# A change to a kernel

A Trainium2 kernel in raw Bass. Each change is traced through the code before it is run; then its result is given, and at the end why.

## The inputs

From the reference program:

~~~python
D_MODEL = 1024
BATCH = 1
SEQ = 512
DEPTH = 1
DEC_BATCH = 1
DEC_SEQ = 64
PAST_LEN = 1024
CHUNK = 64
D_MIX = D_MODEL
D_POOL = D_MIX // 2
POOL_WINDOWS = (2, 4, 8, 16)
N_POOL_GROUPS = len(POOL_WINDOWS)
POOL_GROUP_W = D_POOL // N_POOL_GROUPS
POOL_HIST = max(POOL_WINDOWS) - 1
D_FOX = D_MIX - D_POOL
FOX_HEADS = 8
FOX_HEAD_DIM = D_FOX // FOX_HEADS
Q_BLOCK = 128
N_MEM = 256
MEM_HEADS = 4
MEM_HEAD_DIM = D_MODEL // MEM_HEADS
D_FF = ((8 * D_MODEL // 3 + 127) // 128) * 128
CONV_W = 3
D_IN = D_POOL + 3 * D_FOX + FOX_HEADS
FORGET_BIAS = 3.0
EPS = 1e-6
kernel_name = 'hybrid_pool_fox_stream_encoder_step'
_drawn_inputs = setup_inputs
def setup_inputs(seed: int = 0) -> dict:
    key = jax.random.key(seed)
    ks = jax.random.split(key, 32)
    f32 = jnp.float32
    nrm = lambda k, shape, s: jax.random.normal(k, shape, f32) * s
    inp = {
        'x_prompt': nrm(ks[0], (BATCH, SEQ, D_MODEL), 1.0),
        'x_sample': nrm(ks[1], (DEC_BATCH, DEC_SEQ, D_MODEL), 1.0),
        'cache_fox_k': nrm(ks[2], (DEPTH, DEC_BATCH, PAST_LEN, FOX_HEADS, FOX_HEAD_DIM), 1.0),
        'cache_fox_v': nrm(ks[3], (DEPTH, DEC_BATCH, PAST_LEN, FOX_HEADS, FOX_HEAD_DIM), 1.0),
        'cache_fox_logf': jax.nn.log_sigmoid(FORGET_BIAS + nrm(ks[4], (DEPTH, DEC_BATCH, PAST_LEN, FOX_HEADS), 1.0)),
        'state_pool': nrm(ks[5], (DEPTH, DEC_BATCH, POOL_HIST, D_POOL), 1.0),
        'state_ffn_conv': nrm(ks[6], (DEPTH, DEC_BATCH, CONV_W - 1, D_FF), 1.0),
        'cache_mem_k': nrm(ks[7], (DEPTH, DEC_BATCH, N_MEM, MEM_HEADS, MEM_HEAD_DIM), 1.0),
        'cache_mem_v': nrm(ks[8], (DEPTH, DEC_BATCH, N_MEM, MEM_HEADS, MEM_HEAD_DIM), 1.0),
        'mem_prompt': nrm(ks[9], (BATCH, N_MEM, D_MODEL), 1.0),
        'g_mix': 1.0 + nrm(ks[10], (DEPTH, D_MODEL), 0.05),
        'w_in': nrm(ks[11], (DEPTH, D_MODEL, D_IN), D_MODEL ** -0.5),
        'b_f': FORGET_BIAS + nrm(ks[12], (DEPTH, FOX_HEADS), 0.5),
        'w_pool': nrm(ks[13], (DEPTH, N_POOL_GROUPS, POOL_GROUP_W, POOL_GROUP_W), POOL_GROUP_W ** -0.5),
        'pool_scale': 1.0 + nrm(ks[14], (DEPTH, D_POOL), 0.1),
        'w_o': nrm(ks[15], (DEPTH, D_MIX, D_MODEL), D_MIX ** -0.5),
        'g_xq': 1.0 + nrm(ks[16], (DEPTH, D_MODEL), 0.05),
        'g_mkv': 1.0 + nrm(ks[17], (DEPTH, D_MODEL), 0.05),
        'w_mq': nrm(ks[18], (DEPTH, D_MODEL, D_MODEL), D_MODEL ** -0.5),
        'w_mk': nrm(ks[19], (DEPTH, D_MODEL, D_MODEL), D_MODEL ** -0.5),
        'w_mv': nrm(ks[20], (DEPTH, D_MODEL, D_MODEL), D_MODEL ** -0.5),
        'w_mo': nrm(ks[21], (DEPTH, D_MODEL, D_MODEL), D_MODEL ** -0.5),
        'g_ffn': 1.0 + nrm(ks[22], (DEPTH, D_MODEL), 0.05),
        'w_up': nrm(ks[23], (DEPTH, D_MODEL, 2 * D_FF), D_MODEL ** -0.5),
        'conv_w': nrm(ks[24], (DEPTH, CONV_W, D_FF), CONV_W ** -0.5),
        'conv_b': nrm(ks[25], (DEPTH, D_FF), 0.01),
        'w_down': nrm(ks[26], (DEPTH, D_FF, D_MODEL), D_FF ** -0.5),
        'g_final': 1.0 + nrm(ks[27], (D_MODEL,), 0.05),
    }
    return inp
def setup_inputs(seed=0):
    import zlib
    import numpy as np
    out = dict(_drawn_inputs(seed))
    spreads = {}
    factors = {'cache_fox_logf': 3.535, 'g_xq': 8.0, 'conv_b': 8.0}
    for name, (base, spread) in spreads.items():
        noise = np.random.default_rng([zlib.crc32(name.encode()), seed]).standard_normal(out[name].shape)
        drawn = base * np.exp(spread * noise) if base else spread * noise
        out[name] = __import__('jax').numpy.asarray(drawn.astype(out[name].dtype))
    for name, factor in factors.items():
        out[name] = (out[name] * factor).astype(out[name].dtype)
    return out
~~~

## The kernel

This version passes the check below. Parts that the changes do not touch are left out, as marked.

~~~python
from contextlib import ExitStack
import concourse.bass as bass
from concourse import mybir
from concourse.alu_op_type import AluOpType as ALU
ACT = mybir.ActivationFunctionType
F32 = mybir.dt.float32
F32R = mybir.dt.float32r
X = mybir.AxisListType.X
P = 128
EPS = 1e-6
MASKED = -1e30
DMA_SCRATCH = 3072
class Tally:
    def __init__(self, sem):
        self.sem, self.now = sem, 0
# ... lines 16 to 18 left out
def build(nc, a, o):
    TP, D = a["x_prompt"].shape[1:]
    TS = a["x_sample"].shape[1]
    T = TP + TS
    H = T // 2
    KT = D // P
    PAST, HEADS, DH = a["cache_fox_k"].shape[2:]
    DFOX = HEADS * DH
    PAIRS = HEADS // 2
# ... lines 28 to 33 left out
    NT = TP // P
    CT = PAST // P
    KEYS = PAST + TS
# ... lines 37 to 42 left out
    W_V, W_QK, W_U, W_O, W_MK, W_MV, W_MQ, W_MO = 0, 4, 12, 16, 24, 32, 40, 48
    A_QK, A_U, A_O, A_MQ, A_MO = 0, 8, 16, 24, 32
    W_UP, W_DOWN, A_UP, A_DOWN = [], [], [], []
    w_all, a_all = 56, 40
    for _, nf in CHUNKS:
        W_UP.append(w_all)
        W_DOWN.append(w_all + 2 * nf)
        A_UP.append(a_all)
        A_DOWN.append(a_all + 2 * nf)
        w_all += 2 * nf + KT
        a_all += 2 * nf + KT
    GATE_LO = 32
    ENTRIES, LAG = 2 * NT + 3, 3
    N_ENTRIES = PAIRS * ENTRIES
    def turn_step(g):
        return g + LAG
    KEY_TURNS = (3, 7)
# ... lines 60 to 68 stand in the diff
        UNITS += [3, 3, 2, 2, 3, 4, 4, 3, 2, 3, 3]
    assert sum(UNITS) == 16 * 2 * PAIRS
    UNIT_AT = [sum(UNITS[:s]) for s in range(len(UNITS) + 1)]
    def fill_units(s):
        return range(UNIT_AT[s], UNIT_AT[s + 1]) if s < len(UNITS) else ()
    def halves_after(s):
        return [u // KT for u in fill_units(s - 1) if u % KT == KT - 1] if s >= 1 else []
    LAST_FILL = {N_ENTRIES - 1 + i: [2 * i, 2 * i + 1] for i in range(KT // 2)}
    decay_p_dram = nc.dram_tensor("decay_prompt", (HEADS, TP), F32, kind="Internal").ap()
    x_dram = nc.dram_tensor("x_by_feature", (P, KT * T), F32, kind="Internal").ap()
    decay_s_dram = nc.dram_tensor("decay_sample", (HEADS, KEYS), F32, kind="Internal").ap()
    ctx = ExitStack()
    with ctx:
        slab_bytes = (nc.sbuf_bytes_remaining - 96) // 32 * 32
# ... lines 83 to 115 left out
        logf = place("logf", [HEADS, T])
# ... lines 117 to 129 left out
        fox_stat = place("fox_stat", [P, N_ENTRIES, 4])
# ... lines 131 to 139 left out
        k_new = place("k_new", [P, PAIRS, T])
# ... lines 141 to 156 left out
        v_out = place("v_out", [P, NT + 1, DFOX])
# ... lines 158 to 163 left out
        ones_row = place("ones_row", [HEADS, KEYS])
        cum_p = place("cum_p", [HEADS, TP])
# ... lines 166 to 262 left out
        def sem(name):
            return ctx.enter_context(nc.semaphore(name))
# ... lines 265 to 276 left out
        x_kept, x_saved = sem("x_kept"), sem("x_saved")
# ... lines 278 to 286 left out
        v_copied, v_free = sem("v_copied"), sem("v_free")
# ... lines 288 to 290 left out
        cum_ready, cum_stored, cum_stored_s = sem("cum_ready"), sem("cum_stored"), sem("cum_stored_s")
# ... lines 292 to 304 left out
        wp_landed, wp_hi_ready, wp_ready = sem("wp_landed"), sem("wp_hi_ready"), sem("wp_ready")
# ... lines 306 to 313 left out
        mem_stat_act, mem_stat_dve = sem("mem_stat_act"), sem("mem_stat_dve")
        kv_out, kv_hi = sem("kv_out"), sem("kv_hi")
        kv_lo, values_lo_by_gpsimd = sem("kv_lo"), sem("values_lo_by_gpsimd")
        ck_landed, cv_landed = sem("ck_landed"), sem("cv_landed")
        mk_turned, mk_hi_done, mk_ready = sem("mk_turned"), sem("mk_hi_done"), sem("mk_ready")
        mq_hi = sem("mq_hi")
        ms_done, ms_max, ms_exp, ms_prob = sem("ms_done"), sem("ms_max"), sem("ms_exp"), sem("ms_prob")
        mt_done, mt_hi, mt_ready = sem("mt_done"), sem("mt_hi"), sem("mt_ready")
        mo_done, mo_hi, mo_ready = sem("mo_done"), sem("mo_hi"), sem("mo_ready")
        mo_sample_low, mo_sample_ready = sem("mo_sample_low"), sem("mo_sample_ready")
        conv_second, mq_ready = sem("conv_second"), sem("mq_ready")
        gate_ready, conv_first, conv_ready, silu_ready = sem("gate_ready"), sem("conv_first"), sem("conv_ready"), sem("silu_ready")
        hidden_ready, hidden_hi = sem("hidden_ready"), sem("hidden_hi")
        hidden_free = sem("hidden_free")
# ... lines 328 to 334 stand in the diff
            return acc[:, :, 0:H]
        def by_half(x):
            return x.rearrange("p (h t) -> p h t", h=2)
        def three(mm, out, w, x, first, last):
            mm(out, w[0], x[0], start=first, stop=False)
            mm(out, w[0], x[1], start=False, stop=False)
            return mm(out, w[1], x[0], start=False, stop=last)
        def project(slot, x_hi, x_lo, acc, feature_tiles, total, ready=None, late=1, first=0, last=None):
            last = total - 1 if last is None else last
            for k in feature_tiles:
                if ready is not None and k == total - late:
                    nc.tensor.wait_ge(*ready)
                c = slice(k * P, k * P + P)
                for w, x in ((w_hi, x_hi), (w_hi, x_lo), (w_lo, x_hi)):
# ... lines 349 to 372 left out
        def scaled_minus(out, x, scale, hi):
            return nc.vector.scalar_tensor_tensor(out, x, scale, hi, ALU.mult, ALU.subtract)
# ... lines 375 to 382 left out
            j, e = divmod(g, ENTRIES)
            return j * (2 * NT + 1) + min(e, 2 * NT) + 1
        def prompt_slot(g):
            j, e = divmod(g, ENTRIES)
            return (j * 2 * NT + e) % 4
        def prompt_entry_before(g, back):
            j, e = divmod(g, ENTRIES)
            p = j * 2 * NT + e - back
            return None if p < 0 else p // (2 * NT) * ENTRIES + p % (2 * NT)
        def last_prob_turn(t):
            for b in range(t - 2, -1, -2):
                if TURNS[b][0] == "P":
                    return TURNS[b][1]
            return None
# ... lines 397 to 405 stand in the diff
        def values_of(s):
            return [g for g in (s - LAG - 2, s - LAG - 1) if 0 <= g < N_ENTRIES and turn_step(g) + 1 == s]
        def ends_output(g):
            return g % ENTRIES in (1, 3, 5, 7, ENTRIES - 1)
        def tiles_of(g):
            return (g,) if g % ENTRIES == ENTRIES - 1 else (g - 1, g)
        def ended_before(s, back):
            for g in (s - LAG - back - 1, s - LAG - back):
                if 0 <= g < N_ENTRIES and ends_output(g) and turn_step(g) + back == s:
                    return g
            return None
        OUTPUTS = 5
        def second_head(q, acc):
            at_p = Q_AT[1]
            return [(q[:, at_p:at_p + H], acc[:, 0, 0:H]), (q[:, at_p + H:at_p + TP], acc[:, 1, 0:TP - H]),
                    (q[:, T:T + TS], acc[:, 1, TP - H:H])]
        def half_task(i):
            n, half = W_QK + 2 + i // 2, i % 2
            return n, half, (n - W_QK) // 2, (n - W_QK) % 2
        def query_pieces(q, acc, half):
            at_p = Q_AT[1] + half * H
            first = [(q[0:DH, half * H:half * H + H], acc[0:DH, half, 0:H])]
            if half == 0:
                return first + [(q[DH:P, at_p:at_p + H], acc[DH:P, 0, 0:H])]
            return first + [(q[DH:P, at_p:at_p + TP - H], acc[DH:P, 1, 0:TP - H]), (q[DH:P, T:T + TS], acc[DH:P, 1, TP - H:H])]
        def hi_slots(x):
            return x[..., 1, :]
        def lo_slots(x):
            return x[..., 0, :]
        def by_head(x):
            return x.rearrange("p (h d) -> p h d", d=DH)
        def output_of(g):
            j, e = divmod(g, ENTRIES)
            n = OUTPUTS * j + min(e // 2, OUTPUTS - 1)
            return n, OB[:, n % 2]
# ... lines 441 to 450 stand in the diff
                 + [("m", q) for q in range(4)])
        MEMORY_TURNS = len(MISCS) - 4
        U_ORDER = [3, 2, 1, 0]
        sample_min = sem("sample_min")
        w_in = a["w_in"][0]
        cols_k = "(k p) c -> p k c"
        def turn_shape(e):
            if e < 2 * NT:
                return P, (e % NT + 1) * P
            return (P, 4 * P) if e < ENTRIES - 1 else (TS, P)
        def output_after(s):
            g = ended_before(s, 2)
            return None if g is None else (output_of(g)[0], g)
        def pair_after(s):
# ... lines 465 to 518 left out
        def _(sp):
            sp.dma_start(rows_in[0:KT, 0, :], a["g_mix"][0].rearrange("(k p) -> k p", p=P)).then_inc(g_mix_landed, 16)
            v_cols = slice(DPOOL + 2 * DFOX, DPOOL + 3 * DFOX)
            for t in range(NT + 1):
                x = a["x_prompt"][0, t * P:t * P + P, :] if t < NT else a["x_sample"][0]
                sp.dma_start(x_tok[0:x.shape[0], t, :], x).then_inc(x_landed[t], 16)
                if t == NT - 1:
                    sp.dma_start(w_raw[0][:, 0:DFOX], w_in[0:P, v_cols]).then_inc(weight_first_landed, 16)
            sp.dma_start(w_raw[0][:, DFOX:2 * DFOX], w_in[P:2 * P, v_cols]).then_inc(weight_landed[0], 16)
            sp.dma_start(w_raw[1][:].rearrange("p (k c) -> p k c", k=2),
                         w_in[2 * P:4 * P, v_cols].rearrange(cols_k, p=P)).then_inc(weight_landed[1], 16)
            sp.dma_start(rows_in[0:3 * NF, 1, :], a["conv_w"][0].rearrange("j (f p) -> (j f) p", p=P)).then_inc(more_rows_landed, 16)
            sp.dma_start(rows_in[3 * NF:4 * NF, 1, :], a["conv_b"][0].rearrange("(f p) -> f p", p=P)).then_inc(more_rows_landed, 16)
            sp.dma_start(rows_in[0:2 * NF, 2, :], a["state_ffn_conv"][0, 0].rearrange("s (f p) -> (s f) p", p=P)).then_inc(more_rows_landed, 16)
            sp.dma_start(hist_tok[0:NHIST, :], a["state_pool"][0, 0]).then_inc(more_rows_landed, 16)
            def load(n, slot, source, shape=None):
                if not isinstance(n, int) or n >= 2:
                    sp.wait_ge(weight_lo_ready, n - 1)
# ... lines 537 to 539 left out
                sp.dma_start(dst, source).then_inc(weight_landed[slot], 16)
            for n in range(2, 4):
                load(W_V + n, n % 2, w_in[2 * n * P:2 * n * P + 2 * P, v_cols].rearrange(cols_k, p=P), (2, DFOX))
            for j in range(PAIRS):
                for c in range(2):
                    at_col = DPOOL + c * DFOX + j * P
                    load(W_QK + 2 * j + c, c, w_in[:, at_col:at_col + P].rearrange(cols_k, p=P), (KT, P))
                if j == 0:
                    sp.wait_ge(x_kept, KT + 1)
                    sp.dma_start(x_dram, x_keep[:].rearrange("p k t -> p (k t)")).then_inc(x_saved, 16)
            for n, g in enumerate(U_ORDER):
                load(W_U + n, n % 2, w_in[:, g * P:g * P + P].rearrange(cols_k, p=P), (KT, P))
            for c in range(2):
                load(W_O + c, c, a["w_o"][0][:, c * P:c * P + P].rearrange(cols_k, p=P), (KT, P))
            sp.wait_ge(x_saved, 16)
            sp.wait_ge(pv_done, N_ENTRIES)
            sp.dma_start(x_t[:].rearrange("p k t -> p (k t)"), x_dram).then_inc(misc_landed, 16)
            def by_columns(n0, w, k=KT, off=(0, P), step=2 * P, rounds=KT // 2):
                source = w.rearrange(cols_k, p=P)
                with sp.Fori(0, rounds) as i:
# ... lines 560 to 562 left out
            for i in range(2 * KT):
                w = (a["w_mk"][0] if i < KT else a["w_mv"][0])[i % KT * P:i % KT * P + P, :]
                if i == 4:
                    sp.wait_ge(weight_used, W_O + KT)
                elif i != 5:
                    sp.wait_ge(weight_lo_ready, W_MK + i - (1 if i < 4 else 3))
                raw, landed, _ = memory_raw(i)
                sp.dma_start(raw[:], w).then_inc(landed, 16)
            by_columns(W_MQ, a["w_mq"][0])
            by_columns(W_MO, a["w_mo"][0])
            for k, (f0, nf) in enumerate(CHUNKS):
                by_columns(W_UP[k], a["w_up"][0], off=(f0 * P, DFF + f0 * P), step=P, rounds=nf)
                by_columns(W_DOWN[k], a["w_down"][0, f0 * P:(f0 + nf) * P, :], k=nf)
            for t in range(NT + 1):
                sp.wait_ge(y_ready, t + 1)
# ... lines 578 to 584 stand in the diff
            link = Tally(pool_link)
            def after(ins):
                link.inc(ins)
                pool.wait_ge(pool_link, link.now)
            def small(dst, src):
                pool.dma_start(dst, src).then_inc(small_landed, 16)
            nc.gpsimd.memset(eps[:], EPS).then_inc(early_ready, 1)
            nc.gpsimd.memset(stat[:], 1.0).then_inc(early_ready, 1)
            after(nc.gpsimd.memset(ident[:], 0.0))
            nc.gpsimd.affine_select(out=ident[:], in_=ident[:], compare_op=ALU.not_equal, fill=1.0, base=0,
                                    pattern=[[-1, P]], channel_multiplier=1).then_inc(early_ready, 1)
            n = KT
            for name in ("g_xq", "g_mkv", "g_ffn"):
                pool.dma_start(rows_in[n:n + KT, 0, :], a[name][0].rearrange("(k p) -> k p", p=P)).then_inc(rows_landed, 16)
# ... lines 599 to 602 left out
            for x in flat_a + flat_b:
                nc.gpsimd.memset(f32(x[:, KT * T:]), 0.0).then_inc(consts_ready, 1)
            for x in (wf_hi, wf_both):
                nc.gpsimd.memset(f32(x[:]), 0.0).then_inc(consts_ready, 1)
            pool.wait_ge(x_landed[NT - 1], 16)
            small(wf_raw[:], w_in[:, D_IN - HEADS:D_IN].rearrange(cols_k, p=P))
            small(b_f[:], a["b_f"][0].rearrange("(h x) -> h x", x=1))
            small(cl_tok[:], a["cache_fox_logf"][0, 0].rearrange("(c p) h -> p c h", p=P))
            for x in (q_hi, q_lo):
                nc.gpsimd.memset(f32(x[:]), 0.0).then_inc(consts_ready, 1)
            after(nc.gpsimd.memset(causal[:], 0.0))
            nc.gpsimd.affine_select(out=causal[:], in_=causal[:], compare_op=ALU.is_ge, fill=MASKED, base=0,
                                    pattern=[[-1, P]], channel_multiplier=1).then_inc(masks_ready, 1)
            for t in range(16):
# ... lines 617 to 629 stand in the diff
                row = decay_p_dram[2 * j + h:2 * j + h + 1, :]
                pool.dma_start(decay_p[:, h, ROW:ROW + NT, :].rearrange("p c q -> p (c q)"),
                               row.partition_broadcast(P)).then_inc(decay_landed[h], 16)
            def expand_decay(j, h):
                pool.wait_ge(decay_landed[h], 16 * (j + 1))
                runs = decay_p[:, h]
                for t in (1, 2):
                    nc.gpsimd.tensor_copy(runs[:, RUN[t]:RUN[t] + t, :], runs[:, ROW:ROW + t, :])
                nc.gpsimd.tensor_tensor(runs[:, 0:ROW:NT - 1, :], runs[:, ROW:ROW + NT - 1, :],
                                        causal[:].unsqueeze(1).to_broadcast([P, NT - 1, P]), ALU.add)
                last = runs[:, ROW + NT - 1, :]
                nc.gpsimd.tensor_tensor(last, last, causal[:], ALU.add).then_inc(decay_ready[h], 1)
            def weights_low(n):
                pool.wait_ge(weight_hi_ready, n + 1)
                pool.wait_ge(weight_lo_ready, n)
                for c in range(0, D, 2 * P):
                    c = slice(c, c + 2 * P)
                    ins = nc.gpsimd.tensor_tensor(w_lo[n % 2][:, c], w_raw[n % 2][:, c], f32(w_hi[n % 2][:, c]), ALU.subtract)
                ins.then_inc(weight_lo_ready, 1)
            def cache_values_low(j):
                pool.wait_ge(vc_hi_ready, j + 1)
                raw = vc_raw[:].rearrange("p c (h d) -> p (c h) d", h=2)
                for c in range(0, 2 * CT, 4):
                    c = slice(c, c + 4)
                    ins = nc.gpsimd.tensor_tensor(lo_slots(vc_both[:, c]), raw[:, c], f32(hi_slots(vc_both[:, c])), ALU.subtract)
                ins.then_inc(vc_ready, 1)
# ... lines 656 to 666 left out
                                        ALU.add).then_inc(decay_s_ready, 1)
            def load_sample(j):
                if j >= 1:
                    pool.wait_ge(scores_taken, ENTRIES * j)
                for h in range(2):
                    row = decay_s_dram[2 * j + h:2 * j + h + 1, :]
                    pool.dma_start(decay_s[h * DH:h * DH + DH, :], row.partition_broadcast(DH)).then_inc(decay_s_landed, 16)
            def load_cache_k(j):
                heads = slice(2 * j, 2 * j + 2)
                if j >= 1:
                    pool.wait_ge(turn_done, TURN[("K", j - 1, 1)] + 1)
                pool.dma_start(kc_raw[:], a["cache_fox_k"][0, 0, :, heads, :].rearrange("(c p) h d -> p c (h d)", p=P)).then_inc(cache_k_landed, 16)
            def load_cache_v(j):
                heads = slice(2 * j, 2 * j + 2)
# ... lines 681 to 689 stand in the diff
            pool.wait_ge(v_free, NT + 1)
            expand_decay(0, 1)
            pool.wait_ge(cum_stored_s, 16)
            load_sample(0)
            load_cache_v(0)
            mask_sample(0)
            for j in range(PAIRS):
                if j >= 1:
                    weights_low(W_QK + 2 * j + 3)
# ... lines 699 to 713 stand in the diff
                    load_sample(j + 1)
            pool.wait_ge(turn_done, TURN[("K", PAIRS - 1, 1)] + 1)
            pool.dma_start(wp_raw[:], a["w_pool"][0].rearrange("g c d -> c g d")).then_inc(wp_landed, 16)
            pool.wait_ge(scores_taken, N_ENTRIES - 3)
            pool.wait_ge(acc_free, A_U + 1)
            window(nc.gpsimd, U_ORDER[0], after, sums_of(0)).then_inc(window_ready, 1)
            pool.wait_ge(turn_done, TURN[("P", N_ENTRIES - 4)] + 1)
            pool.wait_ge(acc_free, A_U + 2)
            window(nc.gpsimd, U_ORDER[1], after, sums_of(1)).then_inc(window_ready, 1)
            pool.wait_ge(diff_ready, 1)
            pool.wait_ge(acc_free, A_U + 3)
            window(nc.gpsimd, U_ORDER[2], after, sums_of(2)).then_inc(window_ready, 1)
            pool.wait_ge(weight_used, W_O)
            pool.dma_start(mem_tok[:], a["mem_prompt"][0].rearrange("(t p) d -> p t d", p=P)).then_inc(mem_landed, 16)
            pool.wait_ge(misc_taken, NT + 1)
            pool.dma_start(o["fox_k_prompt"][0, 0].rearrange("(t p) h d -> p t (h d)", p=P), k_tok[:, 0:NT, :]).then_inc(stored, 16)
            pool.dma_start(o["fox_k_sample"][0, 0].rearrange("t h d -> t (h d)"), k_tok[0:TS, NT, :]).then_inc(stored, 16)
            pool.wait_ge(misc_taken, NT + 4)
            pool.dma_start(o["pool_state_prompt"][0, 0], pool_tok[:, 0, :]).then_inc(stored, 16)
            pool.dma_start(o["pool_state_sample"][0, 0], pool_tok[:, 1, :]).then_inc(stored, 16)
            pool.dma_start(o["fox_logf_prompt"][0, 0].rearrange("(t p) h -> p t h", p=P), gate_tok[:, 0:NT, :]).then_inc(stored, 16)
            pool.dma_start(o["fox_logf_sample"][0, 0], gate_tok[0:TS, NT, :]).then_inc(stored, 16)
# ... lines 736 to 739 left out
            pool.dma_start(o["mem_k_prompt"][0, 0].rearrange("(t p) h d -> p t (h d)", p=P), kv_tok[:]).then_inc(stored, 16)
# ... lines 741 to 745 left out
            pool.dma_start(o["mem_v_prompt"][0, 0].rearrange("(t p) h d -> p t (h d)", p=P), kv_tok[:]).then_inc(stored, 16)
# ... lines 747 to 749 left out
            pool.dma_start(o["conv_state_prompt"][0, 0].rearrange("s (f p) -> (s f) p", p=P), conv_tok[0:2 * NF, :]).then_inc(stored, 16)
            pool.dma_start(o["conv_state_sample"][0, 0].rearrange("s (f p) -> (s f) p", p=P), conv_tok[2 * NF:4 * NF, :]).then_inc(stored, 16)
        @block.scalar
        def _(act):
# ... lines 754 to 825 left out
            for t in range(NT):
                bank, scale = ACC[t // 2][:, t % 2], stat[:, 48 + t:49 + t]
                copy(hi_slots(v_both[:, t]), by_head(bank), scale)
                copy(v_out[:, t, :], bank, scale).then_inc(v_copied, 1)
# ... lines 830 to 838 left out
            copy(v_out[0:TS, NT, :], vs_sum[:], scale).then_inc(v_copied, 1)
            def finish_q(j):
                n, b, acc = W_QK + 2 * j, j % 2, ACC[0]
# ... lines 842 to 848 left out
            def finish_k(j):
                n, b, acc = W_QK + 2 * j + 1, j % 2, ACC[j == 0]
                act.wait_ge(weight_used, n + 1)
                copy(by_half(k_hi[:, b, :]), halves(acc)).then_inc(qk_hi_ready, 1)
            def finish_half(i):
                n, half, j, keys = half_task(i)
                if n >= W_U:
# ... lines 856 to 877 left out
            def turned_high(t):
                what = TURNS[t]
# ... lines 880 to 902 left out
            def pool_operand(n):
                act.wait_ge(diff_ready, n + 1)
                if n == 0:
                    act.wait_ge(scores_done, N_ENTRIES)
                copy(diff_hi[:, n, :], diff[:, n % 2, :]).then_inc(diff_hi_ready, 1)
            for s in range(STEPS):
# ... lines 909 to 911 left out
                if e == 6 and j < PAIRS:
# ... lines 913 to 918 left out
                if s < N_ENTRIES and e < ENTRIES - 1:
# ... lines 920 to 931 left out
                if s < N_ENTRIES and e == ENTRIES - 1:
# ... lines 933 to 939 left out
                if s in MIX_STEPS:
                    pool_operand(MIX_STEPS.index(s))
                if s == MIX_STEPS[0]:
# ... lines 943 to 948 left out
            act.wait_ge(pv_done, N_ENTRIES)
# ... lines 950 to 988 left out
            residual_steps(W_O, 0, 1)
            def memory_weights(i):
                raw, landed, count = memory_raw(i)
                act.wait_ge(landed, count)
                act.wait_ge(weight_lo_ready, W_MK + i - 1)
                act.wait_ge(weight_high_used, i - 1)
                copy(w_hi[i % 2][:], raw[:]).then_inc(weight_hi_ready, 1)
            for i in range(2, 6):
                memory_weights(i)
            root(1, ACC[1])
            for i in range(6, KT + 2):
                memory_weights(i)
            act.wait_ge(mem_squared, 1)
            nc.scalar.activation(stat[:, 18:20], stat[:, 16:18], ACT.Sqrt, bias=eps[:],
                                 scale=1.0 / D).then_inc(mem_stat_act, 1)
            act.wait_ge(mem_stat_dve, 1)
            act.wait_ge(stored, 16 * 8)
            def kept(t, bank):
                return copy(kv_tok[:, t, :].rearrange("p (b c) -> p b c", b=2), bank[:], stat[:, 20 + t:21 + t])
            act.wait_ge(weight_used, W_MK + KT)
            for t in range(MT):
                kept(t, (SC, OB)[t]).then_inc(kv_out, 1)
            def memory_keys(s):
                for q in range(4):
                    act.wait_ge(mk_turned, 4 * s + q + 1)
                    copy(mk_hi[:, s, 2 * q:2 * q + 2, :], key_bank(s, q).rearrange("p (k m) -> p k m", k=2)).then_inc(mk_hi_done, 1)
            for k in range(KT):
                if k + 2 < KT:
                    memory_weights(KT + 2 + k)
                else:
                    round_weights(act, W_MV + 2 + k, k % 2)
                if k == 2:
                    memory_keys(0)
            act.wait_ge(weight_used, W_MV + KT)
            for t in range(MT):
                copy(mv_hi[:, 0, t, :].rearrange("p (b c) -> p b c", b=2), ACC[t][:], stat[:, 20 + t:21 + t]).then_inc(kv_hi, 1)
            act.wait_ge(stored, 16 * 9)
            act.wait_ge(mk_turned, 4)
            for t in range(MT):
                act.wait_ge(kv_lo, t + 1)
                kept(t, ACC[t]).then_inc(kv_out, 1)
            def queries(k):
                act.wait_ge(acc_free, A_MQ + 1 + k)
                if k == KT // 2:
                    act.wait_ge(values_lo_by_gpsimd, MT)
                copy(b_hi[:, k, :], gained[:], MSCALE).then_inc(mq_hi, 1)
                round_weights(act, W_MQ + 2 + k, k % 2)
            def exponentials_of(s):
                r = TS if s == SAMPLE else P
                act.wait_ge(ms_max, s + 1)
                if s >= 2:
                    act.wait_ge(mt_done, s - 1)
                for q in range(4):
                    ins = nc.scalar.activation(mp[0:r, s % 2, q, :], memory_scores(s)[0:r, q // 2, q % 2 * MEM:q % 2 * MEM + MEM], ACT.Exp,
# ... lines 1043 to 1114 left out
        def _(dve):
            link = Tally(dve_link)
            add, mult, sub = ALU.add, ALU.mult, ALU.subtract
# ... lines 1118 to 1124 left out
            def normed_value(k):
                if k >= 2:
                    dve.wait_ge(normed_ready, k - 1)
                nc.vector.scalar_tensor_tensor(normed[:, k % 2, :], x_keep[:, k, :], g_mix[:, k:k + 1], inv_rms[:], mult,
                                               mult).then_inc(normed_made, 1)
# ... lines 1130 to 1140 left out
            nc.vector.tensor_tensor(x_gained_s[:], SC[:, 0].rearrange("p (k t) -> p k t", k=KT),
                                    g_mix.unsqueeze(2).to_broadcast([P, KT, TS]), mult).then_inc(hs_gained, 1)
# ... lines 1143 to 1201 left out
            def value_low(t):
                dve.wait_ge(v_copied, t + 1)
                scaled_minus(lo_slots(v_both[:, t]), by_head(ACC[t // 2][:, t % 2]), stat[:, 48 + t:49 + t],
                             f32(hi_slots(v_both[:, t]))).then_inc(v_free, 1)
            value_low(0)
            value_low(1)
            dve.wait_ge(gate_done, 1)
            nc.vector.tensor_copy(by_half(z[:]), OB[GATE_LO:GATE_LO + HEADS, :, 0:H]).then_inc(gate_low, 1)
            dve.wait_ge(gate_low, 1)
            nc.vector.scalar_tensor_tensor(by_half(z[:]), OB[0:HEADS, :, 0:H], b_f[:], by_half(z[:]), add,
                                           add).then_inc(gate_dve, 1)
            dve.wait_ge(gate_dve, 1)
            after(nc.vector.tensor_scalar(z_min[:], z[:], 0.0, None, ALU.min))
            rest_of_weights(dve, 5, 1)
            value_low(2)
            value_low(3)
# ... lines 1218 to 1228 stand in the diff
                scaled_minus(by_half(q_lo[0:DH, b, 0:T]), halves(acc[0:DH]), QSCALE, by_half(f32(q_hi[0:DH, b, 0:T])))
                for (d, x), (hi, _) in zip(second_head(q_lo[DH:P, b], acc[DH:P]), second_head(q_hi[DH:P, b], acc[DH:P])):
                    ins = scaled_minus(d, x, QSCALE, f32(hi))
                ins.then_inc(acc_free, 1)
            def finish_k(j):
                b, acc = j % 2, ACC[j == 0]
                dve.wait_ge(qk_hi_ready, 2 * j + 2)
                minus(by_half(k_lo[:, b, :]), halves(acc), by_half(f32(k_hi[:, b, :]))).then_inc(acc_free, 1)
            def finish_half(i):
                n, half, j, keys = half_task(i)
                b, acc = j % 2, ACC[0]
                if n >= W_U:
                    g = U_ORDER[n - W_U]
                    if half == 0:
# ... lines 1243 to 1257 left out
            def finish_u(n, slot):
                g, acc = U_ORDER[n], ACC[slot]
                dve.wait_ge(weight_used, W_U + n + 1)
# ... lines 1261 to 1263 left out
            def mix(n):
# ... lines 1265 to 1274 left out
                nc.vector.scalar_tensor_tensor(d[:, w - 1:TP], total[:, NHIST + w - 1:NHIST + TP], 1.0 / w,
                                               u[:, NHIST + w - 1:NHIST + TP], mult, sub)
                nc.vector.scalar_tensor_tensor(d[:, TP:T], total[:, U_S:U_S + TS], 1.0 / w,
                                               u[:, U_S:U_S + TS], mult, sub)
                c = slice(NHIST, NHIST + w - 1)
                after(nc.vector.tensor_tensor(d[:, 0:w - 1], total[:, c], early_count[:, 0:w - 1], mult))
                nc.vector.tensor_tensor(d[:, 0:w - 1], d[:, 0:w - 1], u[:, c], sub).then_inc(diff_ready, 1)
# ... lines 1282 to 1286 left out
            dve.wait_ge(v_copied, NT + 1)
# ... lines 1288 to 1290 left out
            nc.vector.tensor_tensor_scan(cum_s[:], ones_row[:], log_s[:], 0.0, mult, sub).then_inc(cum_ready, 1)
            for s in range(STEPS):
# ... lines 1293 to 1295 left out
                if s < N_ENTRIES:
# ... lines 1297 to 1306 left out
                    if e < 2 * NT:
                        before = prompt_entry_before(s, 4)
                        if before is not None:
                            dve.wait_ge(turn_done, TURN[("P", before)] + 1)
# ... lines 1311 to 1315 left out
                    else:
                        c = e - 2 * NT
                        if c == 0:
                            dve.wait_ge(decay_s_ready, j + 1)
                            if j >= 1:
                                dve.wait_ge(turn_done, TURN[("P", ENTRIES * j - 1)] + 1)
# ... lines 1322 to 1330 left out
                if 0 <= g < N_ENTRIES and ends_output(g):
# ... lines 1332 to 1334 left out
                for t in turns_of(s):
                    what = TURNS[t]
# ... lines 1337 to 1345 left out
                if out is not None:
# ... lines 1347 to 1358 left out
                    if m < OUTPUTS - 1:
                        dst = o_sum[j_o % 2][m // 2 * DH:m // 2 * DH + DH, m % 2 * wide:m % 2 * wide + wide]
                        ins = nc.vector.tensor_tensor(dst.rearrange("p (g q) -> p g q", q=q), x, bank[0:DH, :, 1], mult)
                    else:
                        for h in range(2):
                            ins = nc.vector.tensor_tensor(o_sum[j_o % 2][h * DH:h * DH + DH, TP:T], x[:, h], bank[0:DH, h, 1], mult)
                    ins.then_inc(o_free, 1)
                if pair_after(s) == PAIRS - 1:
                    dve.wait_ge(o_hi_ready, PAIRS)
                    minus(b_lo[:, GROUPS + PAIRS - 1, :], o_sum[(PAIRS - 1) % 2][:],
                          f32(b_hi[:, GROUPS + PAIRS - 1, :])).then_inc(o_low_last, 1)
                if s in MIX_STEPS:
                    mix(MIX_STEPS.index(s))
                    mixed_low(MIX_STEPS.index(s))
                if s == MIX_STEPS[1]:
                    dve.wait_ge(wp_hi_ready, 1)
                    minus(wp_lo[:], wp_raw[:], f32(wp_hi[:])).then_inc(wp_ready, 1)
                if s == N_ENTRIES + 3:
# ... lines 1377 to 1380 left out
                if n is not None and n >= W_U + 3:
# ... lines 1382 to 1410 left out
            def residual_steps(w0, first, gain, lo, hi):
                nc.vector.memset(square_sum[:], 0.0).then_inc(sum_ready, 1)
                with dve.Fori(0, KT // 2) as i:
                    for c in range(2):
# ... lines 1415 to 1420 left out
                        nc.vector.tensor_tensor(gained[:], x, gain[:, bass.ds(k, 1)].to_broadcast([P, T]),
                                                mult).then_inc(gained_ready, 1)
# ... lines 1423 to 1460 left out
            def queries(k):
                dve.wait_ge(weight_used, W_MQ + 1 + k)
                dve.wait_ge(mq_ready, k)
                nc.vector.tensor_tensor(by_half(gained[:]), halves((SC, OB)[k % 2]), by_half(inv_rms[:]), mult).then_inc(acc_free, 1)
# ... lines 1465 to 1469 left out
            def maxima(s):
# ... lines 1471 to 1473 left out
                nc.vector.tensor_scalar(mem_stat[0:r, n, 4:8], mem_stat[0:r, n, 0:4], -1.0, None, mult).then_inc(ms_max, 1)
            def normalise(s):
# ... lines 1476 to 1478 left out
                for q in range(4):
                    ins = nc.vector.tensor_scalar(mp[0:r, s % 2, q, :], mp[0:r, s % 2, q, :],
                                                  mem_stat[0:r, n, 12 + q:13 + q], None, mult)
# ... lines 1482 to 1535 left out
            for k, (f0, nf) in enumerate(CHUNKS):
                with dve.Fori(0, nf) as i:
# ... lines 1538 to 1542 left out
                    nc.vector.tensor_tensor(gate[:, 2:2 + H], acc[:, 0, 0:H], inv_rms[:, 0:H], mult)
                    nc.vector.tensor_tensor(gate[:, 2 + H:2 + TP], acc[:, 1, 0:TP - H], inv_rms[:, H:TP], mult)
                    nc.vector.tensor_tensor(gate[:, GAP + 2:TE], acc[:, 1, TP - H:H], inv_rms[:, TP:T], mult).then_inc(acc_free, 1)
# ... lines 1546 to 1553 left out
                    nc.vector.scalar_tensor_tensor(conv_b[:, 2:TE], gate[:, 1:TE - 1], par[:, 1:2], conv_a[:, 2:TE],
                                                   mult, add).then_inc(conv_second, 1)
                    dve.wait_ge(conv_second, i + (f0 + 1))
                    nc.vector.scalar_tensor_tensor(conv_a[:, 2:TE], gate[:, 0:TE - 2], par[:, 0:1], conv_b[:, 2:TE],
                                                   mult, add).then_inc(conv_ready, 1)
                    dve.wait_ge(weight_used, i * 2 + (W_UP[k] + 2))
                    nc.vector.tensor_tensor(by_half(up_b[:]), halves(ACC[1]), by_half(inv_rms[:]), mult).then_inc(acc_free, 1)
                    dve.wait_ge(acc_free, i * 2 + (A_UP[k] + 2))
                    dve.wait_ge(silu_ready, f + 1)
                    nc.vector.tensor_tensor(hidden[:, 0:TP], silu[:, 0:TP], up_b[:, 0:TP], mult)
                    nc.vector.tensor_tensor(hidden[:, TP:T], silu[:, GAP:GAP + TS], up_b[:, TP:T], mult).then_inc(hidden_ready, 1)
# ... lines 1565 to 1580 left out
            for t in range(NT + 1):
# ... lines 1582 to 1584 left out
                nc.vector.scalar_tensor_tensor(y_tok[0:r, t, :].rearrange("p (b c) -> p b c", b=2), final_bank(t)[0:r],
                                               stat[0:r, 56 + t:57 + t], g_final[0:r, :].rearrange("p (b c) -> p b c", b=2),
                                               mult, mult).then_inc(y_ready, 1)
        @block.tensor
        def _(pe):
# ... lines 1590 to 1605 left out
            def values(k):
                n, sub = W_V + k // 2, k % 2
# ... lines 1608 to 1612 left out
                c = slice(sub * DFOX, sub * DFOX + DFOX)
# ... lines 1614 to 1623 left out
                if sub == 1:
# ... lines 1625 to 1667 left out
            pe.wait_ge(weight_lo_ready, W_QK + 1)
# ... lines 1669 to 1674 left out
            pe.wait_ge(weight_lo_ready, W_QK + 2)
            pe.wait_ge(v_free, 4)
            project(1, a_hi, a_lo, ACC[1], range(KT), KT)
            def turn_into(t):
                what = TURNS[t]
# ... lines 1680 to 1701 left out
            def fill(s):
                for u in fill_units(s):
                    n, half, _, _ = half_task(u // KT)
                    k = u % KT
                    if k == 0:
                        if half == 0:
                            pe.wait_ge(weight_lo_ready, n + 1)
                        if n == W_QK + 2:
                            pe.wait_ge(acc_free, A_QK + 1)
                        elif half == 0:
                            pe.wait_ge(half_free, n - W_QK - 2)
                        else:
                            pe.wait_ge(acc_free, A_QK + n - W_QK)
# ... lines 1715 to 1719 left out
            for s in range(STEPS):
# ... lines 1721 to 1723 left out
                if s < N_ENTRIES:
# ... lines 1725 to 1737 left out
                    elif e < ENTRIES - 1:
                        c = slice((e - 2 * NT) * 512, (e - 2 * NT) * 512 + 512)
                        pe.wait_ge(turn_ready, TURN[("K", j, e - 2 * NT)] + 1)
# ... lines 1741 to 1750 left out
                if s in LAST_FILL:
                    if s == N_ENTRIES - 1:
                        pe.wait_ge(weight_lo_ready, W_U + 3)
# ... lines 1754 to 1758 left out
                for g in values_of(s):
                    jg, eg = divmod(g, ENTRIES)
                    t = TURN[("P", g)]
# ... lines 1762 to 1791 left out
            pe.wait_ge(weight_lo_ready, W_U + 4)
            pe.wait_ge(turn_ready, len(TURNS))
            project(1, a_hi, a_lo, ACC[1], range(KT), KT)
            def pool_map(n):
                g, bank = U_ORDER[n], pool_bank(n)
                pe.wait_ge(diff_lo_ready, n + 1)
                if n >= 1:
                    pe.wait_ge(acc_free, A_U + 3 + n)
                for w, x in ((wp_hi, diff_hi), (wp_hi, diff_lo), (wp_lo, diff_hi)):
                    for h in range(2):
                        ins = mm(bank[:, h, 0:H], w[:, g, :], x[:, n, h * H:h * H + H],
                                 start=(w is wp_hi and x is diff_hi), stop=(w is wp_lo))
                ins.then_inc(pool_done, 1)
            def misc_turn(n):
# ... lines 1806 to 1811 left out
                if kind == "k":
                    r = P if m < NT else TS
                    for j in range(PAIRS):
                        ins = turn(bank[0:r, j * P:j * P + P], k_new[:, j, m * P:m * P + r], ident[:])
                elif kind == "u":
                    end = (NHIST + TP, U_S + TS)[m]
                    for g in range(GROUPS):
                        ins = turn(bank[0:NHIST, g * P:g * P + P], u_all[:, g, end - NHIST:end], ident[:])
                elif kind == "f":
                    for t in range(NT + 1):
                        r = P if t < NT else TS
                        ins = turn(bank[0:r, t * HEADS:t * HEADS + HEADS], logf[:, t * P:t * P + r], ident[0:HEADS, 0:HEADS])
                else:
                    pe.wait_ge(mem_landed, 16)
                    for c in range(2):
                        for t in range(MT):
                            ins = turn(bank[:, c * MEM + t * P:c * MEM + t * P + P],
                                       mem_tok[:, t, (2 * m + c) * P:(2 * m + c) * P + P], ident[:])
                ins.then_inc(misc_turned, 1)
# ... lines 1831 to 1840 stand in the diff
            pe.wait_ge(acc_free, A_U + 3)
            output_part(0, range(GROUPS, KT))
            for n in range(1, GROUPS):
                pool_map(n)
                for m in range(2 * n, min(2 * n + 2, MEMORY_TURNS)):
                    misc_turn(m)
            def mean(n, value, bank):
                pe.wait_ge(sum_ready, value)
                for h in range(2):
                    ins = mm(bank[:, h, 0:H], mean_w[:], square_sum[:, h * H:h * H + H], start=True, stop=True)
                ins.then_inc(mean_done, 1)
            def project_all(w0, a0, x_hi, x_lo, total=KT, rounds=KT // 2, ready=None, late=1, second=None):
                with pe.Fori(0, rounds) as i:
                    for c in range(2):
# ... lines 1855 to 2043 left out
def declare(nc, shapes):
# ... lines 2045 to 2049 left out
    outs = [('y_prompt', (batch, tp, d)), ('y_sample', (batch, ts, d)),
            ('fox_k_prompt', (depth, batch, tp, heads, dh)), ('fox_v_prompt', (depth, batch, tp, heads, dh)),
# ... lines 2052 to 2069 left out
~~~

## The check

Each version is built for the chip and then run in the instruction-level simulator with its race detector on. The run must end, and the outputs must be finite and agree with the reference within bounds. A version can fail by a data race, a semaphore race, a deadlock, NaN or inf, wrong values, a read of memory that it has not written, or a refusal by the build. The simulator fills memory that was never written with NaN and refuses most reads of bytes that still belong to an earlier tile.

## Change 1, to the kernel above

~~~diff
--- before.py
+++ after.py
@@ -60,9 +60,9 @@
     TURNS = []
     for s in range(N_ENTRIES + LAG + 1):
         j, e = divmod(s, ENTRIES)
+        TURNS += [("P", g) for g in range(N_ENTRIES) if turn_step(g) == s]
         if j < PAIRS and e in KEY_TURNS:
             TURNS.append(("K", j, KEY_TURNS.index(e)))
-        TURNS += [("P", g) for g in range(N_ENTRIES) if turn_step(g) == s]
     TURN = {what: n for n, what in enumerate(TURNS)}
     UNITS = [4, 4, 3, 3, 3, 3, 3, 3, 3, 3]
     for j in range(1, PAIRS):
@@ -328,7 +328,7 @@
         conv_turned, conv_tok_ready = sem("conv_turned"), sem("conv_tok_ready")
         y_turned, y_squared, y_root, y_ready = sem("y_turned"), sem("y_squared"), sem("y_root"), sem("y_ready")
         g_final_landed = sem("g_final_landed")
-        stored, y_stored = sem("stored"), sem("y_stored")
+        stored, y_stored, v_stored = sem("stored"), sem("y_stored"), sem("v_stored")
         act_link, dve_link, pool_link = sem("act_link"), sem("dve_link"), sem("pool_link")
         block = ctx.enter_context(nc.Block())
         def halves(acc):
@@ -397,9 +397,9 @@
         def turns_of(s):
             j, e = divmod(s, ENTRIES)
             found = []
+            found += [TURN[("P", g)] for g in (s - LAG - 1, s - LAG) if 0 <= g < N_ENTRIES and turn_step(g) == s]
             if j < PAIRS and e in KEY_TURNS:
                 found.append(TURN[("K", j, KEY_TURNS.index(e))])
-            found += [TURN[("P", g)] for g in (s - LAG - 1, s - LAG) if 0 <= g < N_ENTRIES and turn_step(g) == s]
             return found
         def early_turns(s):
             return [t for t in turns_of(s) if TURNS[t][0] == "K" or TURNS[t][1] % ENTRIES != 2 * NT]
@@ -441,10 +441,10 @@
         def output_bank_free(n):
             return None if n < 2 else n - 1
         STEPS = N_ENTRIES + LAG + 4
-        MIX_STEPS = [N_ENTRIES + 1, N_ENTRIES + 2]
+        MIX_STEPS = [N_ENTRIES + 2, N_ENTRIES + 3]
         def weights_after(s):
             j, e = divmod(s, ENTRIES)
-            if j < PAIRS and e == (7 if j < PAIRS - 1 else 5):
+            if j < PAIRS and e == 5:
                 return W_QK + 2 * (j + 2)
             return W_QK + 2 * (j + 1) + 1 if e == 1 and j >= 1 else None
         MISCS = ([("k", t) for t in range(NT + 1)] + [("f", 0), ("u", 0), ("u", 1)]
@@ -578,7 +578,8 @@
                 y = o["y_prompt"][0, t * P:t * P + P, :] if t < NT else o["y_sample"][0]
                 sp.dma_start(y, y_tok[0:y.shape[0], t, :]).then_inc(y_stored, 16)
             sp.wait_ge(y_stored, 16 * (NT + 1))
-            N_STORED = 2 + 2 + 2 + 2 + 2 + 2
+            sp.wait_ge(v_stored, 16)
+            N_STORED = 1 + 2 + 2 + 2 + 2 + 2
             sp.wait_ge(stored, 16 * N_STORED)
         @block.gpsimd
         def _(pool):
@@ -617,13 +618,12 @@
                 nc.gpsimd.memset(early_count[:, t:t + 1], 1.0 / (t + 1))
             pool.wait_ge(cols_turned, 2)
             nc.gpsimd.memset(u_all[:, :, 0:NHIST], 0.0).then_inc(masks_ready, 1)
+            pool.wait_ge(v_copied, NT)
+            pool.dma_start(o["fox_v_prompt"][0, 0].rearrange("(t p) h d -> p t (h d)", p=P), v_out[:, 0:NT, :]).then_inc(v_stored, 16)
             pool.wait_ge(v_copied, NT + 1)
-            pool.dma_start(o["fox_v_prompt"][0, 0].rearrange("(t p) h d -> p t (h d)", p=P), v_out[:, 0:NT, :]).then_inc(stored, 16)
             pool.dma_start(o["fox_v_sample"][0, 0].rearrange("t h d -> t (h d)"), v_out[0:TS, NT, :]).then_inc(stored, 16)
             pool.wait_ge(cum_ready, 1)
             pool.dma_start(decay_p_dram, cum_p[:]).then_inc(cum_stored, 16)
-            pool.wait_ge(stored, 32)
-            pool.wait_ge(x_saved, 16)
             def load_decay(j, h):
                 if j >= 1:
                     pool.wait_ge(scores_taken, ENTRIES * (j - 1) + NT * (h + 1))
@@ -681,9 +681,12 @@
                 if j >= 1:
                     pool.wait_ge(vc_ready, j)
                 pool.dma_start(vc_raw[:], a["cache_fox_v"][0, 0, :, heads, :].rearrange("(c p) h d -> p c (h d)", p=P)).then_inc(cache_v_landed, 16)
-            load_cache_k(0)
+            pool.wait_ge(x_saved, 16)
+            pool.wait_ge(v_stored, 16)
             pool.wait_ge(cum_stored, 16)
             load_decay(0, 0)
+            load_cache_k(0)
+            pool.wait_ge(stored, 16)
             load_decay(0, 1)
             pool.wait_ge(cum_ready, 2)
             pool.dma_start(decay_s_dram, cum_s[:]).then_inc(cum_stored_s, 16)
@@ -699,15 +702,14 @@
                     mask_sample(j)
                 if j + 1 < PAIRS:
                     load_decay(j + 1, 0)
+                weights_low(W_QK + 2 * j + 4)
+                cache_values_low(j)
+                if j + 1 < PAIRS:
+                    load_cache_v(j + 1)
                     load_cache_k(j + 1)
-                if j == PAIRS - 1:
-                    weights_low(W_U + 2)
-                cache_values_low(j)
                 if j >= 1:
                     output_low(j - 1)
                 if j + 1 < PAIRS:
-                    load_cache_v(j + 1)
-                    weights_low(W_QK + 2 * j + 4)
                     expand_decay(j + 1, 0)
                     load_decay(j + 1, 1)
                     expand_decay(j + 1, 1)
@@ -1218,11 +1220,11 @@
             after(nc.vector.memset(ones_row[:], 1.0))
             dve.wait_ge(gate_act, 1)
             after(minus(logf[:], z_min[:], z_abs[:]))
+            nc.vector.tensor_tensor_scan(cum_p[:], ones_row[:, 0:TP], logf[:, 0:TP], 0.0, mult, sub).then_inc(cum_ready, 1)
             dve.wait_ge(gate_done, 2)
             nc.vector.tensor_copy(log_s[:, 0:PAST].rearrange("h (b t) -> h b t", b=2), SC[0:HEADS]).then_inc(gate_dve, 1)
             nc.vector.tensor_copy(log_s[:, PAST:KEYS], logf[:, TP:T]).then_inc(gate_dve, 1)
             dve.wait_ge(gate_dve, 3)
-            nc.vector.tensor_tensor_scan(cum_p[:], ones_row[:, 0:TP], logf[:, 0:TP], 0.0, mult, sub).then_inc(cum_ready, 1)
             def finish_q(j):
                 b, acc = j % 2, ACC[0]
                 dve.wait_ge(qk_hi_ready, 2 * j + 1)
@@ -1831,10 +1833,10 @@
             def output_part(c, feature_tiles):
                 project(c, b_hi, b_lo, ACC[c], feature_tiles, KT, first=GROUPS, last=GROUPS - 1)
             pe.wait_ge(scores_taken, N_ENTRIES)
+            pe.wait_ge(wp_ready, 1)
+            pool_map(0)
             pe.wait_ge(o_low_ready, PAIRS - 1)
             pe.wait_ge(o_low_last, 1)
-            pe.wait_ge(wp_ready, 1)
-            pool_map(0)
             misc_turn(0)
             misc_turn(1)
             pe.wait_ge(weight_lo_ready, W_O + 1)
~~~

### Trace

1. The hunks, in order.
- a. `TURNS`: in a step, the "P" turn now precedes the "K" turn; changes `TURN` indices, turn-bank parity, `turn_done`, `turn_ready`.
- b. New semaphore `v_stored`.
- c. `turns_of`: same swap as a.
- d. `MIX_STEPS` moves from [45, 46] to [46, 47]; `weights_after` fires at e = 5 for every j; touches `weight_hi_ready`, `w_hi`, `diff_ready`, `wp_ready`.
- e. SP final waits: `v_stored` 16, `N_STORED` 12 to 11.
- f. Pool: `fox_v_prompt` store waits `v_copied` NT and increments `v_stored`; waits `stored` 32 and `x_saved` 16 removed here.
- g. Pool: `x_saved`, `v_stored`, `stored` 16 waits placed around `load_decay(0, 0)`, `load_cache_k(0)`.
- h. Pool loop: `weights_low`, `cache_values_low`, `load_cache_v` move earlier.
- i. DVE: the `cum_p` scan moves up.
- j. PE: `pool_map(0)` moves before the `o_low_*` waits.

2. Constants: NT = 4, PAIRS = 4, ENTRIES = 11, N_ENTRIES = 44, LAG = 3, STEPS = 51, MT = 2, W_O = 16, W_MK = 24, W_MV = 32.

3. Hunks e, f: every DMA that increments `stored`, in Pool's order, after the change: 1 `fox_v_sample`; 2, 3 `fox_k_prompt`, `fox_k_sample`; 4, 5 the `pool_state` pair; 6, 7 the `fox_logf` pair; 8 `mem_k_prompt`; 9 `mem_v_prompt`; 10, 11 the `conv_state` pair. The total is 11, and the passing 12 equals these plus `fox_v_prompt`, so no further increment hides in the omitted lines. `N_STORED = 1 + 2 + 2 + 2 + 2 + 2` = 11, 176 in all, matches, and `sp.wait_ge(v_stored, 16)` covers the moved store.

4. Do other waiters on `stored` still match the new numbering? The ACT stream keeps two unchanged constants:
- `act.wait_ge(stored, 16 * 8)` before `kept(t, (SC, OB)[t]).then_inc(kv_out, 1)`;
- `act.wait_ge(stored, 16 * 9)` before `kept(t, ACC[t]).then_inc(kv_out, 1)`.
In the passing version eight stores (v, k, pool, logf pairs) come before `mem_k_prompt`, so 128 meant "all eight early stores done", and 144 meant "`mem_k_prompt` has finished reading `kv_tok`". The diff touches no line between 950 and 1043, so both constants stand.

5. After the change the early stores number seven: `stored` reaches 16 × 7 = 112 once `fox_logf_sample` lands. The value 128 needs the eighth increment, which is `pool.dma_start(o["mem_k_prompt"]..., kv_tok[:]).then_inc(stored, 16)`. Its source `kv_tok` is written, in the printed code, only by `kept`, and the first `kept` sits after `act.wait_ge(stored, 16 * 8)` in ACT's own stream. ACT therefore waits for a DMA whose data ACT has not yet produced.

6. Does Pool issue that DMA anyway? Lines 736 to 739, just before it, are left out, so the wait is not quoted. The printed lines bound the case: the passing version is race-free, the DMA reads `kv_tok` written by `kept`, and `kept` came after ACT's 128 wait there as well; hence some wait before the DMA depends on ACT passing that line (`kv_out` is the semaphore `kept` increments). That wait is unchanged. The cycle: ACT needs `stored` ≥ 128; the eighth increment needs Pool to issue `mem_k_prompt`; Pool needs ACT's `kept`. Stores 9 to 11 stand later in Pool's stream and cannot fill the count. `stored` sticks at 112 on every schedule. The 144 wait has the same off-by-one against `mem_v_prompt`, but is never reached.

7. Hunk f, the early store: it reads `v_out[:, 0:4, :]`. ACT's `copy(v_out[:, t, :], bank, scale).then_inc(v_copied, 1)` for t = 0..3 gives `v_copied` 1..4, so `wait_ge(v_copied, NT)` covers all four tiles. The sample copy gives 5 and gates `fox_v_sample`. Both reads are ordered.

8. Hunk g: the old `stored` 32 wait guarded both v stores before any load. Now `v_stored` 16 and `x_saved` 16 precede `load_decay(0, 0)` and `load_cache_k(0)`, while `stored` 16 comes after these two and precedes `load_decay(0, 1)`. At that point only `fox_v_sample` has been issued on `stored`, so 16 has a single meaning. Do `decay_p[:, 0]` or `kc_raw` overlay `v_out[:, 4, :]`, still being read? Most of the placement lines 83 to 163 are left out. The store of `cum_p` no longer has `x_saved` after it, but `x_saved` is waited three lines later, before the first load; nothing is issued between.

9. Hunks a, c: "K" turns fall at s = 3, 7, 14, 18, ...; each of these also holds P(s − 3). Old order: K(0,0) = 0, P(0) = 1; new: P(0) = 0, K(0,0) = 1, P(1) = 2. All printed waits go through `TURN[...]`, e.g. `TURN[("K", j - 1, 1)] + 1`, and `turns_of` gives the same order as `TURNS`, so indices stay ascending within a step. `last_prob_turn` walks same-parity turns from the list itself. The bodies of `turn_into` and `turned_high` are left out.

10. Hunk h, `weight_lo_ready` sequence. Per trip Pool calls `weights_low(W_QK + 2j + 3)` for j ≥ 1, then `W_QK + 2j + 4`: j = 0 gives 8; j = 1 gives 9, 10; j = 2 gives 11, 12; j = 3 gives 13, 14. The last equals the old `W_U + 2` = 14, so the count is unchanged. `weights_low(8)` now blocks Pool until `weight_hi_ready` ≥ 9, which ACT supplies at s = 5 instead of s = 7. That rounding overwrites `w_hi[0]`, weight 6, used in half-tasks 0, 1, units 0..15. `UNIT_AT` = 0, 4, 8, 11, 14, 17: unit 15 runs at step 4, before 5. For j = 1, weight 10 at s = 16 replaces weight 8, units 32..47; `UNIT_AT[10]` = 32, then 35, 38, 40, 42, 45, 49 at s = 16, so unit 47 runs at step 15. No cycle shows. `load_cache_v(j + 1)` waits `vc_ready` j + 1, given by `cache_values_low(j)` just above; `load_cache_k(1)` waits K(0,1) at step 7, and sample values of pair 0 need `vc_ready` only at step 12.

11. Hunk i: the scan reads `ones_row` and `logf[:, 0:TP]`, both written under `after(...)` directly above, so the same-engine read is closed by `after(minus(logf[:], ...))`. `cum_ready` order (prompt 1, sample 2) holds.

12. Hunks d, j: `wp_ready` comes from DVE at s = 47 and `diff_lo_ready` 1 at s = 46, both under STEPS = 51; PE reaches `pool_map(0)` after its loop. `o_low_last` still gates `output_part(0, ...)`. Whether `pool_bank(0)` is still read by DVE's last output is decided in omitted lines; a race there is possible but not shown.

13. Weighing. One new semaphore adds no SBUF space. Steps 8 and 12 leave possible overlay races that rest on unseen lines and would come earlier in time. Step 6 shows a fault certain on every schedule: `act.wait_ge(stored, 16 * 8)` can see at most 112 until ACT itself goes on. The forecast is that the run stops with ACT on that wait and Pool before the `mem_k_prompt` store, a deadlock.

Verdict before the run: it deadlocks (chance of passing: 3 in 100).

### Result

The version deadlocked.

~~~text
DeadlockException: Deadlock detected!
simulate(): machine quiescent with 40 timeline(s) still parked — deadlock:
  core 0 I-1423: parked on SemWait { wait: SyncWait { sync_type: semaphore, id: 248, ant_name: Some("stored"), wait_mode: sem_ge_imm, wait_value: Some(128), wait_reg: None }, receive_overhead_ns: 4 }
  core 0 I-2659: parked on SemWait { wait: SyncWait { sync_type: semaphore, id: 102, ant_name: Some("weight_hi_ready"), wait_mode: sem_ge_imm, wait_value: Some(35), wait_reg: None }, receive_overhead_ns: 11 }
  core 0 I-271: parked on SemWait { wait: SyncWait { sync_type: semaphore, id: 103, ant_name: Some("weight_lo_ready"), wait_mode: sem_ge_imm, wait_value: Some(35), wait_reg: None }, receive_overhead_ns: 0 }
  core 0 I-5348: parked on SemWait { wait: SyncWait { sync_type: semaphore, id: 102, ant_name: Some("weight_hi_ready"), wait_mode: sem_ge_imm, wait_value: Some(35), wait_reg: None }, receive_overhead_ns: 29 }
  core 0 I-5363: parked on DeviceA
~~~

## Trying a fix

Steps 4 to 6 found it: I-1423, parked on `stored` for 128, is ACT's `16 * 8`; seven earlier stores give 112. The repair lowers that count to seven and the 144 wait (`mem_k_prompt` finished) to eight. The message is cut after I-5363.

~~~diff
--- before.py
+++ after.py
@@ -1005,5 +1005,5 @@
                                  scale=1.0 / D).then_inc(mem_stat_act, 1)
             act.wait_ge(mem_stat_dve, 1)
-            act.wait_ge(stored, 16 * 8)
+            act.wait_ge(stored, 16 * 7)
             def kept(t, bank):
                 return copy(kv_tok[:, t, :].rearrange("p (b c) -> p b c", b=2), bank[:], stat[:, 20 + t:21 + t])
@@ -1025,5 +1025,5 @@
             for t in range(MT):
                 copy(mv_hi[:, 0, t, :].rearrange("p (b c) -> p b c", b=2), ACC[t][:], stat[:, 20 + t:21 + t]).then_inc(kv_hi, 1)
-            act.wait_ge(stored, 16 * 9)
+            act.wait_ge(stored, 16 * 8)
             act.wait_ge(mk_turned, 4)
             for t in range(MT):
~~~

With 112, ACT reaches `kept` after the seven early stores; with 128, it refills `kv_tok` only after `mem_k_prompt`. Pool waits for `v_stored` before issuing the k, pool and logf stores, so 112 still implies that `fox_v_prompt` landed. The remaining risk is a left-out wait on `stored` that uses the old numbering, or an overlay race of step 8 that the deadlock hid. Both seem less likely than a pass. Chance of passing: 80 in 100.

The patched version passed the check.

The pass confirms both lowered counts and shows that the overlay doubts brought no race report. No run tried either line alone, and the patched version was not run on a chip. The patch cures the fault: each wait names the store it named before, no order is added, and nothing of the change is given up. The other printed waits on `stored`, Pool's 16 and SP's `N_STORED`, need no mending.

## Why change 1 failed

A wait whose last counted increment depends on the waiter's own later work never passes. The rule follows from the code: an engine does not go past an unmet wait in its own stream. Before the change, eight stores preceded `mem_k_prompt`, so ACT's count was reachable without `kept`. A chip would hang too (not run): the Trainium skill, Debugging Trainium Hangs, names unsatisfiable semaphore waits as a cause of hangs.

The trace in hindsight. Steps 5 and 6 decided it. Step 6 rested on Pool's left-out wait before `mem_k_prompt`; the message, as far as it is printed, confirms ACT's stuck wait, without naming Pool's. The second fault, the 144 wait of step 6, was mended in the same patch, before any run could reach it. Step 8 is false in "three lines later": the definitions from `load_decay` to `load_cache_v` stand between the `cum_p` store and the wait on `x_saved`. Its "nothing is issued between" holds for the printed lines, since definitions issue nothing. Step 9 is false in "All printed waits go through `TURN[...]`": `pe.wait_ge(turn_ready, len(TURNS))` does not, but the swap leaves the length of `TURNS`, and so that count, as it was. The overlay doubts of step 8 and the bank doubt of step 12 rested on left-out lines; the patched version keeps those parts of the change, and the check reports no race.

To carry over. When a DMA is moved off a shared counting semaphore, list every wait on that semaphore in every engine's stream, not just the final total, and recount which DMA each constant now names. Check that none of them depends on work the waiting engine does after its wait.
